# A change to a kernel

A Trainium2 kernel in Tile. Each change is traced through the code before it is run; then its result is given, and at the end why.

## The inputs

From the reference program:

~~~python
D_MODEL = 1024
BATCH = 1
SEQ = 256
DEPTH = 2
HEAD_DIM = 64
MIX_WIDTH = D_MODEL
DIFF_WIDTH = MIX_WIDTH // 2
DIFF_HEADS = DIFF_WIDTH // (2 * HEAD_DIM)
SWA_WIDTH = MIX_WIDTH - DIFF_WIDTH
SWA_Q_HEADS = SWA_WIDTH // HEAD_DIM
SWA_KV_HEADS = 2
SWA_GROUP = SWA_Q_HEADS // SWA_KV_HEADS
WINDOW = 128
BLOCK = 128
D_FF = ((8 * D_MODEL // 3 + 127) // 128) * 128
ROPE_THETA = 10000.0
ALPHA = (2.0 * DEPTH) ** 0.25
BETA = (8.0 * DEPTH) ** -0.25
LN_EPS = 1e-5
RMS_EPS = 1e-5
DQ = DIFF_HEADS * 2 * HEAD_DIM
DK = DIFF_HEADS * 2 * HEAD_DIM
DV = DIFF_HEADS * 2 * HEAD_DIM
SQ = SWA_Q_HEADS * HEAD_DIM
SK = SWA_KV_HEADS * HEAD_DIM
SV = SWA_KV_HEADS * HEAD_DIM
IN_COLS = DQ + DK + DV + SQ + SK + SV
CHUNK = 64
D_A = D_MODEL // 2
S5_H = 16
S5_G = D_A // S5_H
S5_P = 64
DT_MIN = 1e-3
DT_MAX = 1e-1
D_B = D_MODEL - D_A
POOL_WINDOWS = (2, 4, 8, 16)
POOL_GROUPS = len(POOL_WINDOWS)
POOL_C = D_B // POOL_GROUPS
SB_HEADS = 16
SB_HEAD_DIM = D_MODEL // SB_HEADS
TOP_K = 2
def setup_inputs(seed=0):
    out = dict(first_inputs(seed))
    for name, value in second_inputs(seed + 1).items():
        if name != "x":
            out[name + "_2"] = value
    return out
def setup_inputs(seed=0):
    import zlib
    import numpy as np
    out = dict(_drawn_inputs(seed))
    spreads = {}
    factors = {'swa_sink': 8.0,
     's5_lambda_re_2': 8.0,
     's5_b_im_2': 2.894,
     's5_c_re_2': 2.69,
     's5_c_im_2': 3.368,
     'ln_ffn_g_2': 3.963}
    for name, (base, spread) in spreads.items():
        noise = np.random.default_rng([zlib.crc32(name.encode()), seed]).standard_normal(out[name].shape)
        drawn = base * np.exp(spread * noise) if base else spread * noise
        out[name] = jnp.asarray(drawn.astype(out[name].dtype))
    for name, factor in factors.items():
        out[name] = (out[name] * factor).astype(out[name].dtype)
    return out
~~~

## The kernel

This version passes the check below. Parts that the changes do not touch are left out, as marked.

~~~python
import math
from contextlib import ExitStack
import concourse.bass as bass
import concourse.tile as tile
from concourse import mybir
from concourse._compat import with_exitstack
F32 = mybir.dt.float32
F32R = mybir.dt.float32r
BF16 = mybir.dt.bfloat16
I32 = mybir.dt.int32
AF = mybir.ActivationFunctionType
ALU = mybir.AluOpType
# ... lines 13 to 27 left out
class Ring:
    def __init__(self, loads):
# ... lines 30 to 34 left out
        self.done = set()
    def add_pool(self, pool, n, upto=None, tag="ring", left=None):
        self.pools.append([pool, n, [], upto, tag, left])
    def drop_pool(self, pool):
        self.pools = [q for q in self.pools if q[0] is not pool]
    def pump(self):
        while len(self.tiles) < len(self.loads):
            i = len(self.tiles)
            for q in self.pools:
                while q[2] and q[2][0] in self.done:
                    q[2].pop(0)
                if len(q[2]) < q[1] and (q[3] is None or i < q[3]) and q[5] != 0:
# ... lines 47 to 51 left out
            if q[5] is not None:
# ... lines 53 to 60 left out
    def free(self, i):
        self.done.add(i)
        self.pump()
class K:
# ... lines 65 to 85 left out
        return self.ps.tile([P, 512], F32, tag=tag, name="bank_" + tag, bufs=4)
    def evac(self, dst, src):
        self.flip ^= 1
        if self.flip:
            self.nc.scalar.copy(dst, src)
        else:
            self.nc.vector.tensor_copy(dst, src)
    def split(self, hi, lo, src):
        self.nc.scalar.copy(hi, src)
        self.nc.vector.tensor_sub(lo, src, f(hi))
    def sm(self, n, tag):
        return self.lp.tile([P, n], F32, tag="s_" + tag, name="s_" + tag, bufs=3)
    def setup(self):
        nc, I, cp = self.nc, self.I, self.cp
        C = self.consts
        ct = cp.tile([P, NC0], F32, name="consts")
        self.x = self.xp.tile([P, 2, D], F32, tag="x", name="x")
        xin = I["x"].rearrange("b (t p) d -> p (b t) d", p=P)
        nc.scalar.dma_start(ct[:, 0:P], C[:, 0:P])
        nc.sync.dma_start(self.x[:, 0], xin[:, 0])
        self.load_x1 = lambda: nc.sync.dma_start(self.x[:, 1], xin[:, 1])
        self.load_consts = lambda: nc.scalar.dma_start(ct[:, P:], C[:, P:NC0])
        o = 0
        def cut(n):
            nonlocal o
            o += n
            return ct[:, o - n:o]
        self.ident = cut(128)
        self.lowstrict = cut(128)
        self.ones = cut(128)
        self.negtri = cut(128)
        self.rotT = cut(128)
        self.inv = cut(1)
        self.mhalf = cut(8)
        self.gmask = cut(2)
        self.negones = cut(128)
        self.iota64 = cut(64)
        self.desc = cut(16)
        assert o == NC0
    def warm_up(self, n):
        if n == 2:
            self.zeros = self.sp.tile([P, 512], F32, tag="qs", name="zeros", bufs=3)
            self.nc.vector.memset(self.zeros, 0.0)
        b = self.bank()
        for i in range(n):
            self.nc.tensor.matmul(b, self.zeros[:, 0:P], self.zeros, start=(i == 0), stop=(i == n - 1))
    def half_consts(self):
        t = self.cp.tile([P, 4, P], BF16, name="hconsts")
        m = self.sp.tile([P, 4, P], F32, tag="qs", name="masks", bufs=3)
        self.nc.scalar.dma_start(m[:, 0:3], self.consts[:, NC0:NC0 + 384])
        for i in range(4):
            self.nc.gpsimd.tensor_copy(t[:, i], m[:, i] if i < 3 else self.ident)
        self.maskA, self.maskB, self.cmask, self.ident16 = (t[:, i] for i in range(4))
    def transposes_in(self, x, tt):
        nc = self.nc
        for b in range(2):
            pt = self.bank()
            for k in range(4):
                kk = 4 * b + k
                nc.tensor.transpose(pt[:, k * P:(k + 1) * P], x[:, tt, kk * P:(kk + 1) * P], self.ident)
            pv = pt.rearrange("p (k t) -> p k t", k=4)
            hi = self.xh[:, 4 * b:4 * b + 4, tt * P:(tt + 1) * P]
            lo = self.xl[:, 4 * b:4 * b + 4, tt * P:(tt + 1) * P]
            nc.scalar.copy(hi, pv)
            nc.vector.tensor_sub(lo, pv, f(hi))
    def plain_transposes_in(self, x, tt):
        for b in range(2):
            pt = self.bank()
            for k in range(4):
                kk = 4 * b + k
                self.nc.tensor.transpose(pt[:, k * P:(k + 1) * P], x[:, tt, kk * P:(kk + 1) * P], self.ident)
            self.evac(self.xT[:, 4 * b:4 * b + 4, tt * P:(tt + 1) * P], pt.rearrange("p (k t) -> p k t", k=4))
    def new_plain_xT(self, xT=None):
        self.xT = xT or self.xp.tile([P, 8, 256], F32, tag="xh", name="xT")
    def new_xT(self):
        self.xh = self.xp.tile([P, 8, 256], F32R, tag="xh", name="xh")
        self.xl = self.xp.tile([P, 8, 256], F32R, tag="xl", name="xl")
    def load_ln(self, g, b):
        t = self.lp.tile([P, 2, D], F32, tag="lnrow", name="lnrow", bufs=1)
        self.nc.gpsimd.dma_start(t[:, 0], dram(g, 0, [[0, P], [1, D]]))
# ... lines 166 to 172 stand in the diff
        if src is None:
            src = x
# ... lines 175 to 186 stand in the diff
        hc = [slice(0, 512), slice(512, 1024)]
        def resid(tt):
            t = T[tt]
            t["r"] = self.lp.tile([P, D], F32, tag="lnr", name="lnr", bufs=1)
            for h in range(2):
                V.scalar_tensor_tensor(t["r"][:, hc[h]], src[:, tt, hc[h]], alpha, acc[tt][h],
                                       op0=ALU.mult, op1=ALU.add, accum_out=t["s"][:, h:h + 1])
                if h == 0:
                    V.tensor_scalar(t["m0"], t["s"][:, 0:1], -RD / 512, None, op0=ALU.mult)
            V.tensor_scalar(t["mu"], t["s"][:, 0:1], t["s"][:, 1:2], -1.0 / D, op0=ALU.add, op1=ALU.mult)
        def stats(tt):
            t = T[tt]
            for h in range(2):
                jk = self.lp.tile([P, 512], BF16, tag="lnj", name="lnj", bufs=1)
                nc.scalar.activation(jk, t["r"][:, hc[h]], AF.Square, bias=t["m0"], scale=RD,
                                     accum_out=t["q"][:, h:h + 1])
            G.tensor_scalar(t["d"], t["m0"], -1.0 / RD, t["mu"], op0=ALU.mult, op1=ALU.add)
            G.tensor_tensor(t["d"], t["d"], t["d"], op=ALU.mult)
            G.tensor_scalar(t["d"], t["d"], -1.0, eps, op0=ALU.mult, op1=ALU.add)
            G.tensor_scalar(t["d"], t["d"], t["q"][:, 0:1], t["q"][:, 1:2], op0=ALU.add, op1=ALU.add)
            G.tensor_tensor(t["rs"], t["d"], self.mhalf[:, 0:1], op=ALU.pow)
            V.scalar_tensor_tensor(x[:, tt], t["r"], t["mu"], row[:, 0], op0=ALU.add, op1=ALU.mult)
        def scale(tt):
            for h in range(2):
                V.scalar_tensor_tensor(x[:, tt, hc[h]], x[:, tt, hc[h]], T[tt]["rs"], row[:, 1, hc[h]],
                                       op0=ALU.mult, op1=ALU.add)
                if store is not None:
# ... lines 214 to 230 stand in the diff
        if transposed:
            turn(x, 1)
        if done is not None:
            done(1)
    def mark(self, label):
        if self.marks is not None:
            self.marks.append((self.nc.get_next_instruction_name(), label))
    def dump(self, i):
        if self.dbg is not None:
            self.nc.gpsimd.dma_start(self.dbg[i].rearrange("(t p) d -> p t d", p=P), self.x)
    def colunit(self, parts, lo_engs=None):
        hi, lo = self.upools[self.ucount % len(self.upools)]()
        self.ucount += 1
        engs = lo_engs or (self.nc.vector,)
        for i, (sel, src) in enumerate(parts):
            self.nc.scalar.copy(sel(hi), src)
            engs[i % len(engs)].tensor_sub(sel(lo), src, f(sel(hi)))
        return hi, lo
    def unit_pool(self, pool, tags=("ch", "cl"), bufs=1):
        return lambda: tuple(pool.tile([P, 2, 8, P], F32R, tag=t, name="unit", bufs=bufs) for t in tags)
    def rowunit(self, src, lo_eng=None):
        hi = self.sp.tile([P, D], F32R, tag="rh", name="rh", bufs=2)
        lo = self.sp.tile([P, D], F32R, tag="rl", name="rl", bufs=2)
        self.nc.scalar.copy(hi, src)
        (lo_eng or self.nc.vector).tensor_sub(lo, src, f(hi))
        return hi, lo
    def S(self, out, unit, m):
        hi, lo = unit
        for k in range(8):
            a, b = hi[:, m, k, :], lo[:, m, k, :]
            self.nc.tensor.matmul(out, a, self.xh[:, k, :], start=(k == 0), stop=False)
            self.nc.tensor.matmul(out, a, self.xl[:, k, :], start=False, stop=False)
            self.nc.tensor.matmul(out, b, self.xh[:, k, :], start=False, stop=(k == 7))
    def T(self, acc, st, unit, first, last, tts=(0, 1), hs=(0, 1)):
        sh, sl = st
        hi, lo = unit
        mm = self.nc.tensor.matmul
        for tt in tts:
            a, b = sh[:, tt * P:(tt + 1) * P], sl[:, tt * P:(tt + 1) * P]
            for h in hs:
                cols = slice(512 * h, 512 * h + 512)
                mm(acc[tt][h], a, hi[:, cols], start=first, stop=False)
                mm(acc[tt][h], a, lo[:, cols], start=False, stop=False)
                mm(acc[tt][h], b, hi[:, cols], start=False, stop=last)
    def new_acc(self):
        return [[self.bank("acc") for _ in range(2)] for _ in range(2)]
    def ffn_loads(self, w_in, w_out, first=False):
        L = []
        src = lambda c0, n: w_in[:, c0:c0 + n].rearrange("(k p) c -> p k c", p=P)
        if first:
            halves = []
            def gate(t):
                halves.append(t.rearrange("p (k c) -> p k c", k=8))
                self.nc.sync.dma_start(halves[0][:, :, 0:P], src(0, P))
            def up(t):
                halves.append(t.rearrange("p (k c) -> p k c", k=8))
                self.nc.sync.dma_start(halves[1][:, :, 0:P], src(DFF, P))
                self.load_x1()
                for i in range(2):
                    self.nc.sync.dma_start(halves[i][:, :, P:2 * P], src(DFF * i + P, P))
            L += [gate, up]
        for j in range(11):
            for off in (() if first and j == 0 else (0, DFF)):
                L.append(lambda t, j=j, off=off: self.nc.sync.dma_start(
                    t.rearrange("p (k c) -> p k c", k=8),
                    w_in[:, off + 256 * j:off + 256 * j + 256].rearrange("(k p) c -> p k c", p=P)))
            L.append(lambda t, j=j: self.nc.sync.dma_start(
                t.rearrange("p (r c) -> p r c", r=2),
                w_out[256 * j:256 * j + 256, :].rearrange("(r p) c -> p r c", p=P)))
        return L
    def proj_T(self, out, unit, tt):
        hi, lo = unit
        mm = self.nc.tensor.matmul
        sl = slice(tt * P, tt * P + P)
        for b in range(2):
            ks = range(4 * b, 4 * b + 4)
            for k in ks:
                mm(out, self.xh[:, k, sl], hi[:, :, k, :], start=(k == 0), stop=False)
                mm(out, self.xh[:, k, sl], lo[:, :, k, :], start=False, stop=False)
            for k in ks:
                mm(out, self.xl[:, k, sl], hi[:, :, k, :], start=False, stop=(k == 7))
    def T_skew(self, acc, sts, units, first, last):
        n = len(units)
        for tt in range(2):
            for h in range(2):
                for j in range(n):
                    self.T(acc, sts[j], units[j], first and j == 0, last and j == n - 1, tts=(tt,), hs=(h,))
# ... lines 318 to 343 left out
        def second():
            self.pre.append(self.ffn_cols(1, (self.nc.vector, self.nc.gpsimd)))
        return first, second
    def plain_pre(self):
        def first():
            self.pre = [self.plain_unit((self.nc.vector, self.nc.gpsimd))]
        def second():
            self.pre.append(self.plain_unit((self.nc.vector, self.nc.gpsimd)))
        return first, second
    def head(self, j):
        if j == 0:
            self.hb = []
        b = self.bank()[:, :256]
        self.proj_T(b, self.pre[j], 0)
        self.hb.append(b)
    def ffn(self, row, next_pre, hooks={}):
        nc = self.nc
        self.mark("ffn")
        sp = self.sp
        acc = None
        rows = {}
        queue = []
        new_g = lambda: sp.tile([P, 2, 256], F32R, tag="rt", name="gg", bufs=3)
        new_s = lambda: sp.tile([P, 2, 256], F32, tag="qs", name="sg", bufs=3)
        def split_g(gg, cols, src):
            nc.scalar.copy(gg[:, 0, cols], src)
            nc.vector.tensor_sub(gg[:, 1, cols], src, f(gg[:, 0, cols]))
        def down(last=False):
            nonlocal acc
            i, gg = queue.pop(0)
            if acc is None:
                acc = self.new_acc()
            self.T(acc, (gg[:, 0], gg[:, 1]), rows.pop(i), i == 0, last)
            if i + 2 < NF:
                rows[i + 2] = self.ffn_rows(i + 2)
        u = list(self.pre)
        g2 = [new_g() for _ in range(2)]
        tok = {}
        def head(j, tt, fresh=False):
            if tt == 0 and not fresh:
                b = self.hb[j]
            else:
                b = self.bank()[:, :256]
                self.proj_T(b, u[j], tt)
            sg = new_s()
            s, g = sg[:, 0, :P], sg[:, 1, :P]
            nc.scalar.activation(s, b[:, 0:P], AF.Silu)
            nc.vector.tensor_mul(g, s, b[:, P:256])
            tok[j, tt] = g
        def head_tr(j, tt):
            b = self.bank()[:, :P]
            nc.tensor.transpose(b, tok.pop((j, tt)), self.ident)
            split_g(g2[j], slice(tt * P, tt * P + P), b)
        head(0, 0)
        head(1, 0)
        rows[0] = self.ffn_rows(0)
        head_tr(0, 0)
        head(0, 1)
        head_tr(1, 0)
        nxt = self.ffn_cols(2)
        head(1, 1)
        rows[1] = self.ffn_rows(1)
        head_tr(0, 1)
        queue += [(0, g2[0]), (1, g2[1])]
        for i in range(2, NF - 1):
            unit = nxt
            nxt = self.ffn_cols(i + 1)
            pg = self.bank()
            for m in range(2):
                self.S(pg[:, m * 256:m * 256 + 256], unit, m)
            if i == 2:
                head_tr(1, 1)
            sg = new_s()
            s, g = sg[:, 0], sg[:, 1]
            nc.scalar.activation(s, pg[:, 0:256], AF.Silu)
            nc.vector.tensor_mul(g, s, pg[:, 256:512])
            gg = new_g()
            split_g(gg, slice(0, 256), g)
            queue.append((i, gg))
            while len(queue) > (2 if i == 2 else 1):
# ... lines 424 to 443 stand in the diff
        nc.scalar.dma_start(pi, dram(self.I["positions"], 0, [[0, P], [1, 256]]))
        ang = wk.tile([P, 256], F32, name="ang")
        nc.vector.tensor_copy(ang, pi)
        nc.vector.tensor_scalar(ang, ang, self.inv, None, op0=ALU.mult)
        yield
        self.cos = wk.tile([P, 256], F32, name="cos")
        self.sin = wk.tile([P, 256], F32, name="sin")
        for _ in self.sincos_steps(self.sin, self.cos, ang, wk):
            yield
        self.cosq = wk.tile([P, 256], F32, name="cosq")
        self.sinq = wk.tile([P, 256], F32, name="sinq")
        nc.vector.tensor_scalar(self.cosq, self.cos, 0.125, None, op0=ALU.mult)
        nc.vector.tensor_scalar(self.sinq, self.sin, 0.125, None, op0=ALU.mult)
        while True:
            yield
    def sincos(self, sin, cos, ang, pool):
        for _ in self.sincos_steps(sin, cos, ang, pool):
            pass
    def sincos_steps(self, sin, cos, ang, pool):
        nc = self.nc
        n = sin.shape[-1]
        k = pool.tile([sin.shape[0], n], F32, tag="sck", name="sck", bufs=1)
        MAGIC = 12582912.0
        nc.vector.tensor_scalar(k, ang, 1.0 / TWO_PI, None, op0=ALU.mult)
        nc.vector.tensor_scalar(k, k, MAGIC, None, op0=ALU.add)
        nc.vector.tensor_scalar(k, k, -MAGIC, None, op0=ALU.add)
        for c in (6.28125, 0.0019350051879882812, 3.0199159819567e-07):
            nc.vector.scalar_tensor_tensor(ang, k, -c, ang, op0=ALU.mult, op1=ALU.add)
        yield
        PI = 3.1415925
        nc.vector.tensor_scalar(ang, ang, PI, -PI, op0=ALU.min, op1=ALU.max)
        nc.scalar.activation(sin, ang, AF.Sin)
        yield
        nc.vector.tensor_scalar(k, ang, math.pi / 2, TWO_PI, op0=ALU.is_gt, op1=ALU.mult)
        nc.vector.tensor_sub(k, ang, k)
        nc.vector.tensor_scalar(k, k, math.pi / 2, None, op0=ALU.add)
        nc.vector.tensor_scalar(k, k, PI, -PI, op0=ALU.min, op1=ALU.max)
        nc.scalar.activation(cos, k, AF.Sin)
    def mixer_const_loads(self):
        nc, I, cp = self.nc, self.I, self.cp
        q = nc.gpsimd.dma_start
        self.lv, self.gcol, self.sink = [], [], []
        for l in range(2):
            lv = self.wk.tile([P, 256], F32, name=f"lv{l}")
            q(lv, dram(I["diff_lambda"], l * 256, [[0, P], [1, 256]]))
            gc = cp.tile([P, 1], F32, name=f"gcol{l}")
            q(gc, dram(I["diff_subln_g"], l * 128, [[1, P], [1, 1]]))
            sk = cp.tile([P, 8], F32, name=f"sink{l}")
            q(sk, dram(I["swa_sink"], l * 8, [[0, P], [1, 8]]))
            self.lv.append(lv)
            self.gcol.append(gc)
            self.sink.append(sk)
    def mixer_consts(self):
        nc, G, cp = self.nc, self.nc.gpsimd, self.cp
        self.neglam, self.nsink = [], []
        for l in range(2):
            lv, e = self.lv[l], cp.tile([P, 2], F32, name=f"lam{l}")
            v4 = lv.rearrange("p (a b) -> p a b", a=4)
            G.tensor_mul(v4[:, 0:3:2], v4[:, 0:3:2], v4[:, 1:4:2])
            nc.vector.tensor_reduce(e, v4[:, 0:3:2], AX.X, ALU.add)
            self.neglam.append(e)
            G.tensor_scalar(self.gcol[l], self.gcol[l], 1.0 - self.lam_init(l), None, op0=ALU.mult)
            ns = cp.tile([P, 8], F32, name=f"nsink{l}")
            G.tensor_scalar(ns, self.sink[l], -1.0, None, op0=ALU.mult)
            self.nsink.append(ns)
    def lam_init(self, l):
        return 0.8 - 0.6 * math.exp(-0.3 * l)
    def mixer_lambda(self, l):
        e = self.neglam[l]
        nl = self.cp.tile([P, 1], F32, name=f"nlam{l}")
        self.nc.scalar.activation(e, e, AF.Exp)
        self.nc.gpsimd.tensor_sub(nl, e[:, 1:2], e[:, 0:1])
        self.nc.gpsimd.tensor_scalar(nl, nl, -self.lam_init(l), None, op0=ALU.add)
        self.neglam[l] = nl
    def mixer_loads(self, l):
        nc = self.nc
        w_in, w_out = self.I["w_in"][l], self.I["w_out"][l]
        L = []
        for c0 in (2048, 1536, 1792, 0, 512, 256, 768, 1024, 1280):
            L.append(lambda t, c0=c0: nc.sync.dma_start(
# ... lines 524 to 538 left out
    def plain_unit(self, lo_engs=None):
        i, W = self.ring.take()
        W = W.rearrange("p (k m c) -> p m k c", k=8, m=2)
        if lo_engs is None:
# ... lines 543 to 670 left out
    def mixer(self, l, row, next_pre):
# ... lines 672 to 774 left out
        first = lambda b, un: self.T(acc, (ys[0][:, b, :], ys[1][:, b, :]), un, b == 0, False)
# ... lines 776 to 781 left out
        acc = self.new_acc()
        first(0, r0)
        g2 = self.rows_units()
        r2 = next(g2)
# ... lines 786 to 788 left out
        r3 = next(g2)
# ... lines 790 to 835 left out
        for tt in range(2):
            for b in range(2):
                self.T(acc, y(b), units[b], False, False, tts=(tt,))
        next_pre[0]()
        g = self.rows_units()
        units = [next(g), next(g)]
        next_pre[1]()
        self.T_skew(acc, [y(2), y(3)], units, False, True)
        self.layer_norm(acc, False, row, done=self.head)
# ... lines 845 to 889 left out
    def s5_params(self, tp):
# ... lines 891 to 978 left out
        def transposed(dst, src, scale=None):
# ... lines 980 to 982 left out
            if scale is None:
# ... lines 984 to 1051 left out
    def s5_layer(self, wk, sc, projected, row, head, scanned):
# ... lines 1053 to 1108 left out
        def turn(src, i):
            n = pair(i)[0]
            bc = lambda t: t[:, n:n + 5:4, None, :].to_broadcast([P, 2, 2, P])
            p = self.sp.tile([P, 2, 2, P], F32, tag="rt", name="s5p", bufs=3)
            q = sc.tile([P, 2, 2, P], F32, tag="s5q", name="s5q", bufs=2)
            V.tensor_mul(p, src, bc(self.tc_))
            V.tensor_mul(q, src, bc(self.ts_))
            return p, q
        def turned_in(i):
            p, q = turn(xb.pop(i), i)
# ... lines 1119 to 1121 left out
        def scan(i):
# ... lines 1123 to 1127 left out
            p, q = turn(z, i)
# ... lines 1129 to 1189 left out
        acc = None
        def trow(r):
            nonlocal acc
            acc = acc or self.new_acc()
            self.T(acc, (ph[:, r], pl[:, r]), rows.pop(r), r == 0, False)
# ... lines 1195 to 1207 left out
        for i, (c, tt) in enumerate(((0, 0), (0, 1), (1, 0))):
# ... lines 1209 to 1236 left out
        head.load(self.sp, "rt", 3)
# ... lines 1238 to 1286 left out
        for q in range(2):
            self.T(acc, y(q), units[q], False, False)
        g = self.rows_units()
        units = [next(g), next(g)]
        head.pre()
        self.T_skew(acc, [y(2), y(3)], units, False, True)
        self.layer_norm(acc, False, row, "plain", done=head.done, mid=head.mid)
# ... lines 1294 to 1314 left out
    def pair_loads(self, l, pr, last=False):
        es = (2 * pr, 2 * pr + 1)
        L = [self.w13_load(l, e, n, kh) for n in ("moe_w1_2", "moe_w3_2") for kh in range(2) for e in es]
        if last:
# ... lines 1319 to 1330 left out
    def moe_loads(self, l):
        ple = self.ple_loads(l)
        L = ple[:1]
        before = {2: ple[1], 3: ple[2], 4: ple[3], 5: ple[4]}
        for pr in range(9):
# ... lines 1336 to 1340 left out
            if pr in before:
                L.append(before[pr])
        return L
    def moe_head(self, l):
        nc = self.nc
        mm = nc.tensor.matmul
        class H:
# ... lines 1348 to 1358 left out
            def proj(h, tt):
# ... lines 1360 to 1370 left out
                def rest():
                    for c, op in zip(cs, ops):
                        nc.scalar.activation(self.ple[:, tt, c], op, AF.Copy, scale=0.5)
                return rest
            def mid(h):
                return h.proj(0)
            def logits(h, tt):
                for k in range(8):
                    mm(h.rb[:, 16 * tt:16 * tt + 16], self.xT[:, k, tt * P:tt * P + P], self.rw[:, k],
                       start=(k == 0), stop=(k == 7))
            def done(h, tt):
# ... lines 1382 to 1452 left out
    def gather(self, wk, q, early=None):
# ... lines 1454 to 1457 left out
        for tt in range(2):
            nc.vector.tensor_tensor(oh[:, tt], self.iota64[:, None, :].to_broadcast([P, 4, 64]),
                                    self.pos[:, tt, es, None].to_broadcast([P, 4, 64]), op=ALU.is_equal)
        if early is None:
            early = [self.xsplit(wk, k) for k in range(XS)]
        for tt in range(2):
            nc.gpsimd.tensor_mul(og[:, tt], f(oh[:, tt]), self.gate[:, tt, es, None].to_broadcast([P, 4, 64]))
        def products():
            xg = wk.tile([P, 8, 256], F32, tag=f"xg{q % 2}", name="xg", bufs=1)
            for kp in range(4):
                b = self.bank()
                for k in (2 * kp, 2 * kp + 1):
                    xs = early[k] if k < len(early) else self.xsplit(wk, k)
# ... lines 1471 to 1496 left out
        for tt in range(2):
            ohp = f(oh[:, tt].rearrange("p e s -> p (e s)")[:, c0:c0 + 128])
            nc.tensor.transpose(tb[:, tt * P:tt * P + P], ohp, self.ident)
        for tt in range(2):
# ... lines 1501 to 1510 left out
    def pair_down(self, wk, up, get, last=False):
# ... lines 1512 to 1518 left out
        def products():
            yb = [self.bank() for _ in range(2)]
            for fh in range(2):
                by_half = last and fh == 1
# ... lines 1523 to 1543 left out
    def combine(self, acc, dn, first, last):
        yh, yl, ohT = dn
        for h in range(2):
            for tt in range(2):
                cs = slice(512 * h, 512 * h + 512)
                for i, y in enumerate((yh, yl)):
                    self.nc.tensor.matmul(acc[tt][h], ohT[:, tt * P:tt * P + P], y[:, cs],
                                          start=(first and i == 0), stop=(last and i == 1))
    def gate_unit(self):
# ... lines 1553 to 1558 left out
        for tt in range(2):
            for k in range(8):
                nc.tensor.matmul(b[:, 256 * tt:256 * tt + 256], self.xT[:, k, tt * P:tt * P + P], W[:, k],
# ... lines 1562 to 1571 left out
    def moe(self, l, wk, load_row, last=False, done=None, tail=None):
# ... lines 1573 to 1578 left out
        rest = h.proj(1)
        next(steps)
        early = [self.xsplit(wk, k, t, nc.gpsimd) for k, t in enumerate(("xs", "xs", "hs", "hs", "hT", "hT"))]
        rest()
# ... lines 1583 to 1585 left out
        ga = self.gather(wk, 0, early)()
        next(steps)
        self.mark("moe:pairs")
        acc = None
        up, dn, gn = None, None, None
        for pr in range(9):
            if pr == 6:
                row = load_row()
# ... lines 1594 to 1598 left out
            if prev is not None:
                down = self.pair_down(wk, prev, self.ring_get, pr == 8)
                if dn is not None:
# ... lines 1602 to 1604 left out
            if gn is not None:
# ... lines 1606 to 1608 left out
        self.mark("moe:end")
        self.combine(acc, dn, False, True)
        self.moe_rest(l, wk)
        if last:
            self.layer_norm(acc, False, row, transposed=False, src=self.ple, store=done)
        else:
            self.layer_norm(acc, False, row, "plain", self.ple, done, xT=self.sb_xT(wk, "xg0"))
# ... lines 1616 to 1656 left out
    def sb_head(self, tt):
# ... lines 1658 to 1663 left out
        for k in range(8):
            nc.tensor.matmul(self.v0b[:, 256 * tt:256 * tt + 256], self.xT[:, k, tt * P:tt * P + P], W[:, k],
# ... lines 1666 to 1682 left out
        self.new_xT()
        for t in range(2):
            xt, xh, xl = (a[:, :, t * P:t * P + P] for a in (self.xT, self.xh, self.xl))
            nc.scalar.copy(xh, xt)
            (nc.gpsimd, nc.vector)[t].tensor_sub(xl, xt, f(xh))
    def sb_layer(self, wk, sc, projected, row, head, scored):
# ... lines 1689 to 1767 left out
        done = [0]
        def advance(n):
            for _ in range(n):
                h = done[0]
                done[0] += 1
# ... lines 1773 to 1791 left out
        head.load(wk, "pp", 2)
# ... lines 1793 to 1795 left out
        acc = self.new_acc()
        y = lambda q: (yh[:, q, :], yl[:, q, :])
        for u in range(3):
            g = self.rows_units()
            for q in (2 * u, 2 * u + 1):
                self.T(acc, y(q), next(g), q == 0, False)
# ... lines 1802 to 1805 left out
        head.pre()
        self.T_skew(acc, [y(6), y(7)], units, False, True)
        self.layer_norm(acc, False, row, "plain", done=head.done, mid=head.mid)
NX = (3, 3)
XS = 4
def build(ctx, tc, I, consts, out, dbg=None, stop=None, start=0):
# ... lines 1812 to 1846 left out
    with ExitStack() as c1:
# ... lines 1848 to 1850 left out
        with ExitStack() as cr, ExitStack() as c2:
# ... lines 1852 to 1854 left out
            k.new_xT()
            if start == 0:
# ... lines 1857 to 1861 left out
                k.head(0)
                k.transposes_in(k.x, 1)
                k.head(1)
# ... lines 1865 to 1870 left out
            if start == 0:
                first = {}
                def early():
                    k.load_consts()
                    k.half_consts()
                    first["row"] = rows(0, 0)
# ... lines 1877 to 1879 left out
                hooks = {2: early, 4: step, 5: step, 6: step, 7: step, 8: step, 9: k.mixer_consts}
                for l in range(2):
                    k.ffn((lambda: first["row"]) if l == 0 else rows(l, 0), k.mixer_pre(), hooks if l == 0 else {})
# ... lines 1883 to 1888 left out
        if start <= 1:
# ... lines 1890 to 1892 left out
            with ExitStack() as c3:
# ... lines 1894 to 1899 left out
                else:
# ... lines 1901 to 1904 left out
                    for j in range(2):
                        k.head(j)
# ... lines 1907 to 1915 left out
    def moe(l, last):
        with ExitStack() as c1:
            wk = k.pool(c1, "mo")
            k.upools = [A]
            if start == 2 + 2 * l:
# ... lines 1921 to 1924 left out
                h.mid()()
                k.new_plain_xT()
                for tt in range(2):
                    k.plain_transposes_in(k.x, tt)
                    h.done(tt)
# ... lines 1930 to 1934 left out
            def store(tt, cs):
                nc.sync.dma_start(out[0, tt * P:tt * P + P, cs], k.x[:, tt, cs])
            k.moe(l, wk, lambda: k.load_ln(I["ln_ffn_g_2"][l], I["ln_ffn_b_2"][l]), last, store if last else k.sb_head)
# ... lines 1938 to 1944 left out
    if start <= 3:
        with ExitStack() as c1:
# ... lines 1947 to 1955 left out
            if start == 3:
                k.new_plain_xT(k.sb_xT(wk, "sbxT"))
                k.ucount = 0
                for tt in range(2):
                    k.plain_transposes_in(k.x, tt)
# ... lines 1961 to 1965 left out
def make_consts():
# ... lines 1967 to 1983 left out
    g2 = (i // 16) % 2
    gmask = np.stack([g2 == 0, g2 == 1], axis=1) * 1.0
# ... lines 1986 to 1993 left out
    return np.ascontiguousarray(np.concatenate(
        [ident, lowstrict, ones, negtri, R.T, inv, mhalf, gmask, -ones, iota64, desc, maskA, maskB, cmask] + pool,
# ... lines 1996 to 2029 left out
~~~

## The check

Each version is built for the chip and then run in the instruction-level simulator with its race detector on. The run must end, and the outputs must be finite and agree with the reference within bounds. A version can fail by a data race, a semaphore race, a deadlock, NaN or inf, wrong values, a read of memory that it has not written, or a refusal by the build. The simulator fills memory that was never written with NaN and refuses most reads of bytes that still belong to an earlier tile. Tile gives a tile its slot at its first write; tiles of one tag take their slots in the order in which the code first writes them, while other ready work may be reordered; a deadlock over slots is found when the kernel is built.

## Change 1, to the kernel above

~~~diff
--- before.py
+++ after.py
@@ -166,7 +166,7 @@
         self.nc.gpsimd.dma_start(t[:, 1], dram(b, 0, [[0, P], [1, D]]))
         return t
     def layer_norm(self, acc, half, row, transposed=True, src=None, done=None, mid=None, xT=None,
-                   store=None, early=False):
+                   store=None, over=None):
         nc, x = self.nc, self.x
         V, G = nc.vector, nc.gpsimd
         alpha, eps = (2 * ALPHA, 4 * EPS) if half else (ALPHA, EPS)
@@ -175,12 +175,14 @@
         else:
             alpha = 1.0
         self.mark("ln")
-        turn = self.transposes_in
-        if transposed == "plain":
-            self.new_plain_xT(xT)
-            turn = self.plain_transposes_in
-        elif transposed:
-            self.new_xT()
+        turn = self.plain_transposes_in if transposed == "plain" else self.transposes_in
+        def new_T():
+            if transposed == "plain":
+                self.new_plain_xT(xT)
+            elif transposed:
+                self.new_xT()
+        if over is None:
+            new_T()
         RD = 1.0 / math.sqrt(D)
         T = [dict(s=self.sm(2, "ln"), q=self.sm(2, "lq"), m0=self.sm(1, "m0"), mu=self.sm(1, "mu"),
                   d=self.sm(1, "ld"), rs=self.sm(1, "rs")) for _ in range(2)]
@@ -214,17 +216,24 @@
                     store(tt, hc[h])
         resid(0)
         stats(0)
-        if early:
+        if over is None:
+            rest = mid() if mid is not None else None
+            resid(1)
             scale(0)
-        rest = mid() if mid is not None else None
-        resid(1)
-        if not early:
+            stats(1)
+            if rest is not None:
+                rest()
+            if transposed:
+                turn(x, 0)
+        else:
+            over[0]()
             scale(0)
-        stats(1)
-        if rest is not None:
-            rest()
-        if transposed:
+            over[1]()
+            new_T()
             turn(x, 0)
+            over[2]()
+            resid(1)
+            stats(1)
         if done is not None:
             done(0)
         scale(1)
@@ -424,20 +433,24 @@
                 down()
             if i in hooks:
                 hooks[i]()
-        next_pre[0]()
         u[0] = nxt
         g2[0] = new_g()
         _, gg = queue.pop()
         before, last = rows.pop(NF - 2), rows.pop(NF - 1)
-        part = lambda g, r, tt, h, end: self.T(acc, (g[:, 0], g[:, 1]), r, False, end, (tt,), (h,))
-        for tt in range(2):
-            head(0, tt, fresh=True)
-            part(gg, before, tt, 0, False)
-            head_tr(0, tt)
-            part(gg, before, tt, 1, False)
+        def part(g, r, tt, end):
             for h in range(2):
-                part(g2[0], last, tt, h, True)
-        self.layer_norm(acc, True, row() if callable(row) else row, done=self.head, mid=next_pre[1], early=True)
+                self.T(acc, (g[:, 0], g[:, 1]), r, False, end, (tt,), (h,))
+                if h == 0 and not end:
+                    head_tr(0, tt)
+        def over0():
+            head(0, 1, fresh=True)
+            part(gg, before, 1, False)
+        head(0, 0, fresh=True)
+        part(gg, before, 0, False)
+        next_pre[0]()
+        part(g2[0], last, 0, True)
+        self.layer_norm(acc, True, row() if callable(row) else row, done=self.head,
+                        over=(over0, next_pre[1], lambda: part(g2[0], last, 1, True)))
     def rope_tables(self):
         nc, wk = self.nc, self.wk
         pi = wk.tile([P, 256], I32, name="posi")
~~~

### Trace

1. The diff, hunk by hunk.
- Signature: `early=False` becomes `over=None`.
- Set-up: `turn` is picked by an expression. `new_plain_xT`/`new_xT` (tags "xh", "xl") move into `new_T()`, called at once only when `over is None`.
- Body: without `over`, the order is mid, resid(1), scale(0), stats(1), rest, turn. With `over`, it is resid(0), stats(0), over0, scale(0), over[1], new_T, turn(x,0), over[2], resid(1), stats(1).
- `ffn` tail: `next_pre[0]` moves behind the first token tile's head and its NF-2 rows. `part` now loops both h and transposes between them. The second token tile's matmuls (acc banks [1][0], [1][1]) move into layer_norm through `over`.

2. Callers without `over`. The old non-early order was resid(0), stats(0), mid, resid(1), scale(0), stats(1), rest, turn. The new branch gives the same sequence. The printed calls in `mixer`, `s5_layer`, `moe` and `sb_layer` pass no `early`, so the removed keyword leaves no printed caller behind. For `transposed=False`, `new_T` does nothing and `if transposed:` guards the turn. In the `over` branch the turn is unguarded, but `ffn` leaves `transposed=True`.

3. Python names. `part` reads `acc` from `ffn`, set by `down` through `nonlocal` long before. `before`, `last`, `gg` and `g2` are bound before `over0` runs. The third callback is a lambda and is called as `over[2]()`. `next_pre[1]` is `second`, which takes no argument. It used to be `mid`; the printed versions return None, so no returned `rest` is dropped. `new_T` closes over `xT`, which stays None. All resolve.

4. First token tile. `head(0, 0, fresh=True)` projects `u[0] = nxt` from `self.xh[:, k, 0:128]` into a bank, then Silu and multiply, and stores `tok[0,0]`. `part(gg, before, 0, False)` does T for h=0 (start False, stop False), then `head_tr(0, 0)` pops the token and writes `g2[0]` columns 0:128 (hi and lo), then T for h=1. `part(g2[0], last, 0, True)` reads exactly columns 0:128, with `not end` false, so no second pop occurs. Columns 128:256 are not read before they are written.

5. Second token tile. `over0` calls `head(0, 1, fresh=True)`, which stores `tok[0,1]`. `part(gg, before, 1, False)` pops it between the two h values and fills columns 128:256. `over[2]` reads those columns with `last` and stop True. Each acc bank still gets NF-2 before NF-1, and each is closed once. The order of sums inside each bank is the old one, so values do not move.

6. Does `head(0, 1)` read the new, unwritten `xh`? It reads `self.xh` and `self.xl` when called. `over[0]()` runs before `new_T()`, so the names still mean the old tiles. This is the point where a `new_T` left at the top would have read unwritten bytes; the condition `if over is None: new_T()` closes it. After `new_T`, `turn(x, 0)` writes columns 0:128 of all eight k, and `over[2]` reads only gg-type tiles and rows, not `xh`.

7. Slots for "xh" and "xl". The new tiles are first written in `transposes_in(x, 0)`, after every reader of the old ones (`proj_T` in `over0`) in program order. A wait for release therefore points backwards, even with one slot.

8. Column units. The first unit of `next_pre[0]` is formed while `u[0] = nxt` is still to be read by `head(0, 1)`. In the old order it was formed before both reads of `nxt`, so it needed a slot apart from `nxt` there too, and this version needs no more. The second unit may land on `nxt`'s slot. Its call `over[1]` comes after `over0`, which holds the last read of `nxt`. Had it come earlier, its copy would have waited for a later matmul. The pool sizes in `build` are left out, but the demand on them does not grow. `u` is a list copy, so `self.pre = [...]` does not disturb it.

9. Rows. Tags "rh" and "rl" have bufs=2, holding `before` and `last`. `last` now stays live until `over[2]`. Printed code between forms column units, LN scratch and transposes; no `rowunit` call stands there. The pre-function for the mixer is left out, while the printed `second` functions use `ffn_cols` or `plain_unit`. "rt" has three slots: `gg`, `g2[0]` and one spare, with no new `new_g` call. "qs" has three, and `tok` for each tt is consumed before the next head.

10. PSUM. Tag "acc" has four banks and the plain tag four, eight in all. While VectorE reads acc[0][h] in `resid(0)`, TensorE may write acc[1][h]. The Trainium skill's PSUM page makes different banks safe, and each acc tile is a whole 2 KiB bank. The `start=True` of `head(0, 1)` and the transposes clear bits only in their own banks, so the open groups in acc[1] keep theirs. Plain banks in the norm: projection, transpose, two for turn 0, `hb[0]`, two for turn 1, `hb[1]`. Only the `hb` banks stay live, and the rest are released by reads already issued.

11. Can engine orders form a cycle?
- TensorE: over0 matmuls, turn 0, over[2] matmuls, done(0).
- VectorE: resid(0), x[:,0] product, head multiply and split subtractions, scale(0), unit subtractions, turn subtractions, resid(1).
- ScalarE: Squares, Silu, split copies, unit copies, turn copies, Squares of tile 1.
- GpSimd: d and rs of tile 0, unit subtractions, then tile 1.

Turn 0 waits for scale(0), which waits for rs of tile 0. `resid(1)` waits for over[2]. Every wait goes to an earlier instruction; no cycle appears.

12. "lnr" with bufs=1. Tile 0's `r` is read last by the product in `stats(0)`, before `resid(1)` writes tile 1's. `scale(0)` reads x and row only. "lnj" with bufs=1 is scratch in the same order. `resid(1)` reads x[:,1], untouched by tile 0's writes. `stats(1)` follows `resid(1)`, so `mu` and `m0` of tile 1 exist.

13. LN row. `row()` is evaluated as an argument before layer_norm, so before `over0`. It loads "lnrow" from the GpSimd queue. The earlier norm's reads are already behind it, and nothing in `over` needs another row.

14. `done(0)` calls `self.head(0)`, using `self.pre[0]` and xh columns 0:128, written by turn 0. `done(1)` uses `self.pre[1]`, appended in over[1]. Both exist before their reads.

15. Ring. `next_pre[0]` still takes after rows NF-1, and `next_pre[1]` after it. The take order matches the load order; the first call merely comes later than some matmuls that take nothing from the ring.

16. Weighing. No fault was found. The riskiest new access is the old `xh`/`xl` read by `head(0, 1)` inside layer_norm, closed by `over[0]()` standing before `new_T()`. Next is `last` kept live to over[2], covered by the two row slots. Remaining doubt lies in the left-out pools and pre-functions. The forecast is that the check passes.

Verdict before the run: it passes the check (chance of passing: 92 in 100).

### Result

The version passed the check.

## Why change 1 passed

A near version read memory that it had not written, or went out of bounds:

~~~text
RuntimeError: Attempt to read data for sbuf tensor xh_1968 (id: 206) accessed memory that's potentially conflicting with
  - xh_105 (line 161, id: 13)
~~~

From that version to this one:

~~~diff
--- before.py
+++ after.py
@@ -176,10 +176,12 @@
             alpha = 1.0
         self.mark("ln")
-        turn = self.transposes_in
-        if transposed == "plain":
-            self.new_plain_xT(xT)
-            turn = self.plain_transposes_in
-        elif transposed:
-            self.new_xT()
+        turn = self.plain_transposes_in if transposed == "plain" else self.transposes_in
+        def new_T():
+            if transposed == "plain":
+                self.new_plain_xT(xT)
+            elif transposed:
+                self.new_xT()
+        if over is None:
+            new_T()
         RD = 1.0 / math.sqrt(D)
         T = [dict(s=self.sm(2, "ln"), q=self.sm(2, "lq"), m0=self.sm(1, "m0"), mu=self.sm(1, "mu"),
@@ -228,4 +230,5 @@
             scale(0)
             over[1]()
+            new_T()
             turn(x, 0)
             over[2]()
~~~

The weak place is which `xh` tile the last projection of the feed-forward block reads. `over0` calls `head(0, 1, fresh=True)`, and `proj_T` looks up `self.xh` and `self.xl` at that call. The change runs it from inside `layer_norm`, the function that also rebinds those names through `new_xT`.

In this version `if over is None: new_T()` skips the rebinding at the top. `over[0]()` runs first and `new_T()` comes only before `turn(x, 0)`, so `over0` reads the old, filled tiles and the transposes write the new ones.

The near version called `self.new_xT()` at the top. `over0` then read a tile that nothing had written, and the message names it: a read for `xh_1968` touched bytes conflicting with `xh_105`. That the reader was `proj_T` is likely, since the message names no instruction. The rule comes from the check as stated: most reads of bytes that still belong to an earlier tile are refused.

The rest holds too. `over[2]` reads only `g2[0]` and `last`, the first token tile uses only its own 128 columns, and each `acc` bank keeps its order of sums.

The trace in hindsight. The forecast was right. Step 6 decided it: it placed the `over0` read before `new_T()` and said what a `new_T` left at the top would have done, which the near version's run bears out. At least two details are false, and neither of these touches the verdict. Step 13 says that `row()` loads "lnrow" at the call of `layer_norm`; in the first call of `ffn` the lambda only returns `first["row"]`, which the hook `early` had loaded at i = 2. Step 12 says that `scale(0)` reads x and row only; it also reads `T[tt]["rs"]`, though not `r`, so the argument about "lnr" stands. Steps 8 and 9 rested partly on pool sizes and pre-functions that are left out. The pass settles those doubts for the build and the simulator: slots sufficed, no deadlock was found, and values agreed. A run on a chip is not run.

To carry over. When work is moved through a callback into a function that rebinds an attribute such as `self.xh` to a new tile, check for each callback whether it runs before or after the rebinding, and whether the tile it then reads has been written.
